# A change to a kernel

A Trainium2 kernel in Tile. Each change is traced through the code before it is run; then its result is given, and at the end why.

## The inputs

From the reference program:

~~~python
D_MODEL = 1024
BATCH = 1
SEQ = 256
DEPTH = 1
DEC_BATCH = 1
DEC_SEQ = 1024
PAST_LEN = 256
GRID_W = 64
HEAD_DIM = 64
GROUP_W = D_MODEL // 4
MIX_W = 4 * GROUP_W
LRU_W = GROUP_W
LRU_BLOCKS = 4
CONV_W = 4
LRU_C = 8.0
GQA_HEADS = GROUP_W // HEAD_DIM
GQA_KV = GQA_HEADS // 2
NAT_HEADS = GROUP_W // HEAD_DIM
NAT_WR = 8
NAT_WC = 16
RET_HEADS = GROUP_W // HEAD_DIM
RET_CHUNK = 128
D_FF = 11 * D_MODEL // 4
Q_BLOCK = 128
ROPE_BASE = 10000.0
EPS = 1e-6
NEG_INF = -1e30
N_MOD = 9
COL_WIDTHS = (LRU_W, LRU_W,
              GQA_HEADS * HEAD_DIM, GQA_KV * HEAD_DIM, GQA_KV * HEAD_DIM,
              GROUP_W, GROUP_W, GROUP_W,
              GROUP_W, GROUP_W, GROUP_W, GROUP_W)
IN_COLS = 2 * LRU_W + (GQA_HEADS + 2 * GQA_KV) * HEAD_DIM + 3 * GROUP_W + 4 * GROUP_W
kernel_name = 'hybrid_diffusion_prefix_trunk_step'
f32 = jnp.float32
_first_inputs = setup_inputs
_narrow_inputs = setup_inputs
~~~

The reference program's inputs, by name, type and shape:

~~~text
x_prompt: float32 [1, 256, 1024]
x_sample: float32 [1, 1024, 1024]
cache_b_k: float32 [1, 1, 256, 2, 64]
cache_b_v: float32 [1, 1, 256, 2, 64]
cache_c_k: float32 [1, 1, 256, 4, 64]
cache_c_v: float32 [1, 1, 256, 4, 64]
state_lru: float32 [1, 1, 2, 256]
state_ret: float32 [1, 1, 2, 4, 64, 64]
c: float32 [1, 1024]
c_ctx: float32 [1024]
w_mod: float32 [1, 1024, 9216]
b_mod: float32 [1, 9216]
norm_g: float32 [1, 3, 1024]
ffn_w_in: float32 [1, 2, 1024, 5632]
ffn_w_out: float32 [1, 2, 2816, 1024]
w_in: float32 [1, 1024, 2816]
w_out: float32 [1, 1024, 1024]
conv_w: float32 [1, 4, 256]
conv_b: float32 [1, 256]
lru_w_r: float32 [1, 2, 4, 64, 64]
lru_b_r: float32 [1, 2, 256]
lru_w_i: float32 [1, 2, 4, 64, 64]
lru_b_i: float32 [1, 2, 256]
lru_lambda: float32 [1, 2, 256]
gqa_qn: float32 [1, 64]
gqa_kn: float32 [1, 64]
nat_qn: float32 [1, 64]
nat_kn: float32 [1, 64]
nat_bias: float32 [1, 4, 15, 31]
ret_decay: float32 [1, 2, 4]
ret_gn: float32 [1, 256]
~~~

## The kernel

This version passes the check below. Parts that the changes do not touch are left out, as marked.

~~~python
from contextlib import ExitStack
import numpy as np
import concourse.bass as bass
import concourse.tile as tile
from concourse import mybir
from concourse._compat import with_exitstack
F32 = mybir.dt.float32
F32R = mybir.dt.float32r
AF = mybir.ActivationFunctionType
ALU = mybir.AluOpType
AX = mybir.AxisListType
PSUM = bass.MemoryType.PSUM
DRAM = bass.MemoryType.DRAM
P = 128
D = 1024
KT = 8
NLAT = 1024
NCTX = 256
T = NLAT + NCTX
FF = 2816
NFF = FF // P
EPS = 1e-6
CHUNKS = [(0, 512), (512, 512), (1024, 256)]
W5 = 1288
CO = NLAT + 3
KR0 = [0, 0, 0, 2, 4, 6, 8, 8]
SM_FIELDS = [
    ("norm_g", 24), ("bmod", 72), ("conv_w", 8), ("conv_b", 2), ("b_r", 4), ("b_i", 4),
    ("lam", 4), ("decay", 8), ("st_lru", 4), ("gn", 2), ("pos", 4),
]
SM = {}
_o = 0
for _n, _w in SM_FIELDS:
    SM[_n] = (_o, _w)
    _o += _w
NSM = _o
def tok_chunk(t):
    return (t // 4, (t % 4) * P)
@with_exitstack
def trunk_kernel(ctx: ExitStack, tc: tile.TileContext, I: dict, O: dict):
    nc = tc.nc
    V, S, G, TE = nc.vector, nc.scalar, nc.gpsimd, nc.tensor
    def pool(**kw):
        return ctx.enter_context(tc.tile_pool(**kw))
    cp = pool(name="cp", bufs=1)
    hp = pool(name="hp", bufs=1)
    m2 = pool(name="m2", bufs=5)
    rp = pool(name="rp", bufs=2)
    dp = pool(name="dp", bufs=1, space=DRAM)
    def opened(**kw):
        cm = tc.tile_pool(**kw)
        return cm, cm.__enter__()
    def closed(cm):
        cm.__exit__(None, None, None)
    wp_cm, wp = opened(name="wp", bufs=1, side="right")
    wm_cm, wm = opened(name="wm", bufs=2, side="right")
    t5_cm, t5 = opened(name="t5", bufs=12)
    def T5(dt=F32, name="t5t"):
        return t5.tile([P, W5], dt, name=name, tag="t5")
    def M2(dt=F32, name="m2t"):
        return m2.tile([P, 512], dt, name=name, tag="m2")
    ident = cp.tile([P, P], F32, name="ident")
    identr = cp.tile([P, P], F32R, name="identr")
    ones = cp.tile([P, P], F32, name="ones")
    small = cp.tile([P, NSM], F32, name="small")
    eps = cp.tile([P, 1], F32, name="eps")
    cs32 = cp.tile([P, KT, 32], F32, name="cs32")
    modT = cp.tile([P, 9, KT, 2], F32, name="modT")
    scl = cp.tile([P, 3, KT, 2], F32, name="scl")
    def smv(name, i=0, n=1):
        o, w = SM[name]
        return small[:, o + i:o + i + n]
    def load_split(src, n=1024):
        raw = wp.tile([P, 1024], F32, name="raw", tag="raw", bufs=2)
        hi = wp.tile([P, 1024], F32R, name="whi", tag="whi", bufs=4)
        lo = wp.tile([P, 1024], F32R, name="wlo", tag="wlo", bufs=4)
        with tc.high_priority():
            nc.sync.dma_start(raw[:, :n], src)
            S.copy(hi[:, :n], raw[:, :n])
            V.tensor_tensor(lo[:, :n], raw[:, :n], hi[:, :n].bitcast(F32), ALU.subtract)
        return hi, lo
    def split(hi, lo, src):
        S.copy(hi, src)
        V.tensor_tensor(lo, src, hi.bitcast(F32), ALU.subtract)
    x = [None] * KT
    nc.sync.dma_start(small, I["small"])
    cv = M2(name="cv")
    nc.sync.dma_start(cv[:, :16], I["cvec"])
    for d in range(KT):
        x[d] = T5(name=f"x{d}")
    for c, (t0, n) in enumerate(CHUNKS[:1]):
        for d in range(KT):
            nc.sync.dma_start(x[d][:, t0:t0 + n], I["xT"][:, d, t0:t0 + n])
    nc.sync.dma_start(ident, I["ident"])
    V.tensor_copy(identr, ident)
    V.memset(ones, 1.0)
    V.memset(eps, EPS)
    V.memset(cs32, 0.0)
    S.activation(cs32[:, :, 0:2], cv[:, :16].rearrange("p (k v) -> p k v", v=2), AF.Silu)
    psA = tc.tile_pool(name="psA", bufs=1, space=PSUM)
    pA = psA.__enter__()
    def PG(name="pg"):
        return pA.tile([P, 512], F32, name=name, tag="g", bufs=4)
    def PT_(dt=F32, name="ptb"):
        return pA.tile([P, 512], dt, name=name, tag="t", bufs=4)
    def mod_section(s):
        ps = PT_(name="mps")
        for k in range(KT):
            w = wm.tile([P, 1024], F32, name="wmt", tag="wmt")
            nc.sync.dma_start(w, I["wmod"][s, k])
            for c in range(4):
                TE.matmul(ps[32 * c:32 * c + 32, 0:256], cs32[:, k, :], w[:, c * 256:(c + 1) * 256],
                          start=(k == 0), stop=(k == KT - 1))
        msb = M2(name="msb")
        S.copy(msb[:, 0:256], ps[:, 0:256])
        pt = PT_(name="mpt")
        for hf in range(2):
            TE.transpose(pt[:, hf * P:(hf + 1) * P], msb[:, hf * P:(hf + 1) * P], ident)
        o, _ = SM["bmod"]
        bm = small[:, o + 8 * s:o + 8 * s + 8].rearrange("p (c h) -> p h c", h=2)
        for hf in range(2):
            V.tensor_tensor(
                modT[:, s].rearrange("p (c h) v -> p h c v", h=2)[:, hf],
                pt[:, hf * P:(hf + 1) * P].rearrange("p (c r) -> p c r", r=32)[:, :, 0:2],
                bm[:, hf, :, None].to_broadcast([P, 4, 2]), ALU.add)
        if s % 3 == 1:
            n = s // 3
            V.scalar_tensor_tensor(
                scl[:, n].rearrange("p k v -> p (k v)"), modT[:, s].rearrange("p k v -> p (k v)"), 1.0,
                scl[:, n].rearrange("p k v -> p (k v)"), ALU.add, ALU.mult)
        if s in (2, 8):
            V.tensor_scalar(modT[:, s], modT[:, s], 0.5, None, ALU.mult)
    V.tensor_copy(scl.rearrange("p n k v -> p (n k) v"),
                  smv("norm_g", 0, 24)[:, :, None].to_broadcast([P, 24, 2]))
    mod_section(0)
    mod_section(1)
    for c, (t0, n) in enumerate(CHUNKS):
        if c:
            for d in range(KT):
                nc.sync.dma_start(x[d][:, t0:t0 + n], I["xT"][:, d, t0:t0 + n])
    def norm_chunk(n, hh, hl, c):
        t0, w = CHUNKS[c]
        nb = w // P
        v = 1 if c == 2 else 0
        acc = [None, None]
        for d in range(KT):
            sq = M2(name="sq")
            S.activation(sq[:, :w], x[d][:, t0:t0 + w], AF.Square)
            i = 0 if d < 6 else 1
            if acc[i] is None:
                acc[i] = sq
            else:
                (G if i == 0 else V).tensor_tensor(acc[i][:, :w], acc[i][:, :w], sq[:, :w], ALU.add)
        st = PT_(name="nst")
        for tb in range(nb):
            for i in range(2):
                TE.matmul(st[:, tb:tb + 1], acc[i][:, tb * P:(tb + 1) * P], ones[:, 0:1],
                          start=(i == 0), stop=(i == 1))
        rt = rp.tile([P, 4], F32, name="rt", tag="rt")
        S.activation(rt[:, :nb], st[:, :nb], AF.Sqrt, bias=eps, scale=1.0 / D)
        V.reciprocal(rt[:, :nb], rt[:, :nb])
        rs = PT_(name="nrs")
        for tb in range(nb):
            dg = rp.tile([P, P], F32, name="dg", tag="dg")
            V.tensor_scalar(dg, ident, rt[:, tb:tb + 1], None, ALU.mult)
            TE.matmul(rs[:, tb * P:(tb + 1) * P], ones, dg, start=True, stop=True)
        for d in range(KT):
            t = M2(name="nt")
            V.scalar_tensor_tensor(t[:, :w], x[d][:, t0:t0 + w], scl[:, n, d, v:v + 1], rs[:, :w],
                                   ALU.mult, ALU.mult)
            S.activation(hh[c][:, d, :], t[:, :w], AF.Identity, bias=modT[:, 3 * n, d, v:v + 1])
            V.scalar_tensor_tensor(hl[c][:, d, :], t[:, :w], modT[:, 3 * n, d, v:v + 1],
                                   hh[c][:, d, :].bitcast(F32), ALU.add, ALU.subtract)
    def new_h():
        hh = [hp.tile([P, KT, w], F32R, name=f"hh{c}", tag=f"hh{c}") for c, (_, w) in enumerate(CHUNKS)]
        hl = [hp.tile([P, KT, w], F32R, name=f"hl{c}", tag=f"hl{c}") for c, (_, w) in enumerate(CHUNKS)]
        return hh, hl
    def gemm_fm(ps, whi, wlo, hh, hl, c):
        w = CHUNKS[c][1]
        for k in range(KT):
            ws = slice(k * P, (k + 1) * P)
            TE.matmul(ps[:, :w], whi[:, ws], hh[c][:, k, :], start=(k == 0), stop=False)
            TE.matmul(ps[:, :w], whi[:, ws], hl[c][:, k, :], start=False, stop=False)
            TE.matmul(ps[:, :w], wlo[:, ws], hh[c][:, k, :], start=False, stop=(k == KT - 1))
    BL = 2
    def ffn(n, gate, hh, hl, after_block=None, done=None):
        nb = NFF // BL
        for b in range(nb):
            js = [b * BL + jj for jj in range(BL)]
            wab, us = {}, {}
            def fetch(j):
                wab[j] = (load_split(I["w1"][n, j, 0]), load_split(I["w1"][n, j, 1]))
                us[j] = (T5(F32R, "uh"), T5(F32R, "ul"))
            def unit(j, c):
                t0, w = CHUNKS[c]
                pa, pb = PG("pa"), PG("pb")
                gemm_fm(pa, *wab[j][0], hh, hl, c)
                gemm_fm(pb, *wab[j][1], hh, hl, c)
                s = M2(name="silu")
                S.activation(s[:, :w], pa[:, :w], AF.Silu)
                u = M2(name="u")
                V.tensor_tensor(u[:, :w], s[:, :w], pb[:, :w], ALU.mult)
                uh, ul = us[j]
                split(uh[:, t0:t0 + w], ul[:, t0:t0 + w], u[:, :w])
            if b == 0:
                for j in js:
                    fetch(j)
                for c in range(3):
                    for j in js:
                        unit(j, c)
            else:
                for j in js:
                    fetch(j)
                    for c in range(3):
                        unit(j, c)
            wo = {j: load_split(I["w2"][n, j]) for j in js}
            if after_block:
                after_block(b)
            for c, (t0, w) in enumerate(CHUNKS):
                v = 1 if c == 2 else 0
                for d in range(KT):
                    po = PG("po")
                    ds_ = slice(d * P, (d + 1) * P)
                    for j in js:
                        uh, ul = us[j]
                        hi, lo = wo[j]
                        uhc, ulc = uh[:, t0:t0 + w], ul[:, t0:t0 + w]
                        TE.matmul(po[:, :w], hi[:, ds_], uhc, start=(j == js[0]), stop=False)
                        TE.matmul(po[:, :w], hi[:, ds_], ulc, start=False, stop=False)
                        TE.matmul(po[:, :w], lo[:, ds_], uhc, start=False, stop=(j == js[-1]))
                    V.scalar_tensor_tensor(x[d][:, t0:t0 + w], po[:, :w], modT[:, gate, d, v:v + 1],
                                           x[d][:, t0:t0 + w], ALU.mult, ALU.add)
                if b == nb - 1:
                    done(c)
    hh, hl = new_h()
    for c in range(3):
        norm_chunk(0, hh, hl, c)
    order = [2, 3, 4, 5, 6, 7, 8]
    lo_, _ = SM["lam"]
    vv = small[:, lo_:lo_ + 12]
    tiny = cp.tile([P, 10, 12], F32, name="tiny")
    nl = tiny[:, 7, 0:4]
    pl = tiny[:, 8, 0:4]
    lg = tiny[:, 9, 0:8]
    xi = cp.tile([P, 2, 4], F32, name="xi")
    zeta = cp.tile([P, 2, 4], F32, name="zeta")
    g128 = cp.tile([P, 8], F32, name="g128")
    Mt = cp.tile([P, 4, P], F32, name="Mt")
    def tables():
        ab, z, sden, s1, s2, acc, spv = (tiny[:, i] for i in range(7))
        V.scalar_tensor_tensor(ab, vv, -1.0, vv, ALU.mult, ALU.max)
        S.activation(z, ab, AF.Exp, scale=-1.0)
        V.tensor_scalar(sden, z, 2.0, None, ALU.add)
        V.reciprocal(sden, sden)
        V.tensor_tensor(s1, z, sden, ALU.mult)
        V.tensor_tensor(s2, s1, s1, ALU.mult)
        V.tensor_scalar(acc, s2, 2.0 / 17, 2.0 / 15, ALU.mult, ALU.add)
        for m in (13, 11, 9, 7, 5, 3, 1):
            V.tensor_tensor(acc, acc, s2, ALU.mult)
            V.tensor_scalar(acc, acc, 2.0 / m, None, ALU.add)
        V.tensor_tensor(acc, acc, s1, ALU.mult)
        V.tensor_scalar(spv, vv, -1.0, 0.0, ALU.mult, ALU.max)
        V.tensor_tensor(spv, spv, acc, ALU.add)
        V.tensor_scalar(nl, spv[:, 0:4], -8.0, None, ALU.mult)
        V.tensor_scalar(pl, spv[:, 0:4], 8.0, None, ALU.mult)
        V.tensor_scalar(lg, spv[:, 4:12], -1.0, None, ALU.mult)
        for dr in range(2):
            S.activation(xi[:, dr], lg[:, 4 * dr:4 * dr + 4], AF.Exp, scale=smv("pos", dr))
            S.activation(zeta[:, dr], lg[:, 4 * dr:4 * dr + 4], AF.Exp, scale=smv("pos", 2 + dr))
        S.activation(g128, lg, AF.Exp, scale=128.0)
        V.tensor_scalar(zeta, zeta, 0.125, None, ALU.mult)
        rtab = M2(name="rtab")
        nc.sync.dma_start(rtab, I["rtab"])
        mtmp = M2(name="mtmp")
        for h in range(4):
            S.activation(Mt[:, h], rtab[:, 0:128], AF.Exp, scale=lg[:, h:h + 1])
            S.activation(mtmp[:, 0:128], rtab[:, 128:256], AF.Exp, scale=lg[:, 4 + h:5 + h])
            V.tensor_tensor(Mt[:, h], Mt[:, h], rtab[:, 256:384], ALU.mult)
            V.tensor_tensor(mtmp[:, 0:128], mtmp[:, 0:128], rtab[:, 384:512], ALU.mult)
            V.tensor_tensor(Mt[:, h], Mt[:, h], mtmp[:, 0:128], ALU.add)
    def after(b):
        if b < len(order):
            mod_section(order[b])
        if b == len(order):
            tables()
    xs = dp.tile([KT, P, T], F32, name="xs")
    h2 = {}
    def done1(c):
        t0, w = CHUNKS[c]
        if not h2:
            h2[0] = new_h()
        norm_chunk(1, *h2[0], c)
        for d in range(KT):
            nc.sync.dma_start(xs[d][:, t0:t0 + w], x[d][:, t0:t0 + w])
    ffn(0, 2, hh, hl, after_block=after, done=done1)
    hh, hl = h2[0]
    closed(t5_cm)
    closed(wm_cm)
    sp_cm, sp = opened(name="sp", bufs=4)
    t5_cm, t5 = opened(name="t5m", bufs=10)
    xa, ga = [None] * 2, [None] * 2
    wA = [load_split(I["wfm"][i]) for i in range(4)]
    for f in range(2):
        xa[f] = T5(name=f"xa{f}")
        V.memset(xa[f][:, 0:2], 0.0)
        V.memset(xa[f][:, 1026:1029], 0.0)
        V.memset(xa[f][:, 1285:1286], 0.0)
        ga[f] = T5(name=f"ga{f}")
    for c, (t0, n) in enumerate(CHUNKS):
        for i in (0, 2, 1, 3):
            ps = PG("pa_")
            gemm_fm(ps, *wA[i], hh, hl, c)
            f = i % 2
            if i < 2:
                o = t0 + 2 if c < 2 else 1029
                S.copy(xa[f][:, o:o + n], ps[:, :n])
            else:
                o = t0 if c < 2 else CO
                S.copy(ga[f][:, o:o + n], ps[:, :n])
    W = CO + NCTX
    SEG = [(0, 512), (512, 512), (CO, 256)]
    hfin = sp.tile([P, 2, 2], F32, name="hfin", bufs=1)
    ya = [None] * 2
    def a_process(f):
        gw = wpool_g[f]
        xc = T5(name="xc")
        cw, _ = SM["conv_w"]
        V.tensor_scalar(xc[:, :W], xa[f][:, 0:W], small[:, cw + 4 * f:cw + 4 * f + 1], None, ALU.mult)
        for i in range(1, 4):
            V.scalar_tensor_tensor(xc[:, :W], xa[f][:, i:i + W], small[:, cw + 4 * f + i:cw + 4 * f + i + 1],
                                   xc[:, :W], ALU.mult, ALU.add)
        V.tensor_scalar(xc[:, :W], xc[:, :W], smv("conv_b", f), None, ALU.add)
        rr, ii = [None] * 2, [None] * 2
        for dr in range(2):
            rr[dr], ii[dr] = T5(name="rr"), T5(name="ii")
            for gi, dst, bn in ((0, rr[dr], "b_r"), (1, ii[dr], "b_i")):
                V.memset(dst[:, NLAT:CO], 0.0)
                for (o, n) in SEG:
                    ps = PG("pgate")
                    TE.matmul(ps[:, :n], gw[:, (2 * gi + dr) * P:(2 * gi + dr + 1) * P], xc[:, o:o + n],
                              start=True, stop=True)
                    S.activation(dst[:, o:o + n], ps[:, :n], AF.Sigmoid, bias=smv(bn, 2 * dr + f))
        tt = [None] * 2
        for dr in range(2):
            q = 2 * dr + f
            tt[dr] = T5(name="tt")
            V.tensor_tensor(ii[dr][:, :W], ii[dr][:, :W], xc[:, :W], ALU.mult)
            S.activation(tt[dr][:, :W], rr[dr][:, :W], AF.Tanh, scale=pl[:, q:q + 1])
            S.activation(rr[dr][:, :W], rr[dr][:, :W], AF.Exp, scale=nl[:, q:q + 1])
            for (o, n) in ((0, 512), (512, 515), (CO, 256)):
                n = min(n, 512)
                a2 = M2(name="a2")
                G.tensor_tensor(a2[:, :n], rr[dr][:, o:o + n], rr[dr][:, o:o + n], ALU.mult)
                V.scalar_tensor_tensor(tt[dr][:, o:o + n], a2[:, :n], 1.0, tt[dr][:, o:o + n], ALU.add, ALU.mult)
        for dr in range(2):
            S.activation(tt[dr][:, :W], tt[dr][:, :W], AF.Sqrt)
            V.tensor_tensor(ii[dr][:, :W], ii[dr][:, :W], tt[dr][:, :W], ALU.mult)
            for (o, n, ini) in ((0, NLAT, smv("st_lru", 2 * dr + f)), (CO, NCTX, 0.0)):
                sl = slice(o, o + n) if dr == 0 else slice(o + n - 1, o - 1 if o else None, -1)
                V.tensor_tensor_scan(tt[dr][:, sl], rr[dr][:, sl], ii[dr][:, sl], ini, ALU.mult, ALU.add)
        S.activation(ga[f][:, :NLAT], ga[f][:, :NLAT], AF.Gelu_apprx_tanh)
        S.activation(ga[f][:, CO:W], ga[f][:, CO:W], AF.Gelu_apprx_tanh)
# ... lines 363 to 365 left out
        for (o, n) in ((0, NLAT), (CO, NCTX)):
            G.tensor_tensor(tt[0][:, o:o + n], tt[0][:, o:o + n], tt[1][:, o:o + n], ALU.add)
            V.tensor_tensor(y[:, o:o + n], y[:, o:o + n], tt[0][:, o:o + n], ALU.mult)
        ya[f] = y
    gwt = sp.tile([P, 1024], F32, name="gwt", bufs=1)
    nc.sync.dma_start(gwt.rearrange("p (f n) -> p f n", f=2), I["gw"].rearrange("f p n -> p f n"))
    wpool_g = [gwt[:, 0:512], gwt[:, 512:1024]]
    def gemm_tm(ps, wts, nk, n, t):
        c, o = tok_chunk(t)
        for k in range(KT):
            hi, lo = wts[k // nk]
            ks = slice((k % nk) * n, (k % nk) * n + n)
            TE.matmul(ps[:, :n], hh[c][:, k, o:o + P], hi[:, ks], start=(k == 0), stop=False)
            TE.matmul(ps[:, :n], hl[c][:, k, o:o + P], hi[:, ks], start=False, stop=False)
            TE.matmul(ps[:, :n], hh[c][:, k, o:o + P], lo[:, ks], start=False, stop=(k == KT - 1))
    sfin = sp.tile([P, 4, 64], F32, name="sfin", bufs=1)
    yd = [None] * 2
    dsc = dp.tile([2, 10, P, 384], F32, name="dsc")
    gsc = dp.tile([2, P, T], F32, name="gsc")
    def d_gemm(p):
        w = load_split(I["wfm"][4 + p])
        for c, (t0, n) in enumerate(CHUNKS):
            ps = PG("pgd")
            gemm_fm(ps, *w, hh, hl, c)
            g = M2(name="graw")
            S.copy(g[:, :n], ps[:, :n])
            nc.sync.dma_start(gsc[p][:, t0:t0 + n], g[:, :n])
        wts = [load_split(I["wd"][p, kk], 768) for kk in range(4)]
        for t in range(10):
            ps = PG("pd")
            gemm_tm(ps, wts, 2, 384, t)
            r = M2(name="draw")
            (S.copy if t % 2 else V.tensor_copy)(r[:, :384], ps[:, :384])
            nc.sync.dma_start(dsc[p, t], r[:, :384])
    def d_load(p):
        gd, qt, kt, vt = T5(name="gd"), T5(name="dq"), T5(name="dk"), T5(name="dv")
        for i, dst in enumerate((qt, kt, vt)):
            nc.sync.dma_start(dst[:, :T].rearrange("p (t e) -> p t e", e=P),
                              dsc[p, :, :, i * P:(i + 1) * P].rearrange("t p e -> p t e"))
        nc.sync.dma_start(gd[:, :T], gsc[p])
        S.activation(gd[:, :T], gd[:, :T], AF.Silu)
        return gd, qt, kt, vt
    def d_process(p, gd, qt, kt, vt):
        osb = T5(name="dosb")
        Sb = T5(name="dstate")[:, :1280].rearrange("p (e t d) -> p e t d", e=2, d=64)
        Sst = [Sb[:, 0], Sb[:, 1]]
        for e in range(2):
# ... lines 413 to 421 left out
            for t in range(10):
                kz = sp.tile([P, 2, 64], F32, name="kz", tag="kz", bufs=3)
                ksl = kt[:, t * P + 64 * e:t * P + 64 * e + 64]
                for dr in range(2):
                    G.tensor_scalar(kz[:, dr], ksl, zeta[:, dr, h:h + 1], None, ALU.mult)
                dst = up[:, t * 64:(t + 1) * 64] if t < 8 else upc[:, (t - 8) * 64:(t - 7) * 64]
                TE.matmul(dst, kz.rearrange("p a b -> p (a b)"), vt[:, t * P + 64 * e:t * P + 64 * e + 64],
                          start=True, stop=True)
            def step(out, prev, u, sl, dr):
                V.scalar_tensor_tensor(out, prev, g128[sl, 4 * dr + h:4 * dr + h + 1], u, ALU.mult, ALU.add)
            f_, b_ = slice(0, 64), slice(64, 128)
            for i in range(7):
# ... lines 434 to 440 left out
        for t in range(10):
# ... lines 442 to 444 left out
            qx = sp.tile([P, 2, 2, 64], F32, name="qx", tag="qx", bufs=2)
            TE.transpose(po[:, 128:256], qt[:, ts_], ident)
            TE.transpose(po[:, 256:384], kt[:, ts_], ident)
            qkT = sp.tile([P, 2, P], F32, name="qkT", tag="qkT", bufs=2)
            S.copy(qkT.rearrange("p a b -> p (a b)"), po[:, 128:384])
            for e in range(2):
                h = 2 * p + e
                es = slice(64 * e, 64 * e + 64)
                sT = psS[:, 0:P] if e == 0 else po[:, 384:512]
                TE.matmul(sT, qkT[es, 1], qkT[es, 0], start=True, stop=True)
                for dr in range(2):
# ... lines 456 to 458 left out
            sm = sp.tile([P, 2, P], F32, name="smk", tag="smk", bufs=2)
            V.tensor_tensor(sm[:, 0], psS[:, 0:P], Mt[:, 2 * p], ALU.mult)
            V.tensor_tensor(sm[:, 1], po[:, 384:512], Mt[:, 2 * p + 1], ALU.mult)
            qxT = sp.tile([P, 2, P], F32, name="qxT", tag="qxT", bufs=2)
# ... lines 463 to 468 left out
        stt = sp.tile([P, 20, 6], F32, name="bst", tag="bst", bufs=1)
        mv = sp.tile([P, 20, 2], F32, name="bmv", tag="bmv", bufs=1)
# ... lines 471 to 475 left out
        rs = sp.tile([P, 20], F32, name="brs", tag="brs", bufs=1)
        S.activation(rs, mv[:, :, 1], AF.Sqrt, bias=eps)
        V.reciprocal(rs, rs)
        V.tensor_tensor(ov, ov, mv[:, :, 0:1].to_broadcast([P, 20, 64]), ALU.subtract)
        V.tensor_tensor(ov, ov, rs[:, :, None].to_broadcast([P, 20, 64]), ALU.mult)
        for t0 in range(0, 10, 4):
            n = min(4, 10 - t0)
# ... lines 483 to 485 left out
            sl = slice(t0 * P, (t0 + n) * P)
            V.scalar_tensor_tensor(gd[:, sl], pt[:, :n * P], smv("gn", p), gd[:, sl], ALU.mult, ALU.mult)
        yd[p] = gd
    bwq = sp.tile([P, 6, 64], F32, name="bwq", bufs=1)
    cwq = sp.tile([P, 8, 64], F32, name="cwq", bufs=1)
# ... lines 491 to 494 left out
    def head_norm(raw, nh, wq):
        sq = M2(name="hsq")
        n = nh * 64
        G.tensor_tensor(sq[:, :n], raw[:, :n], raw[:, :n], ALU.mult)
        ss = sp.tile([P, 8], F32, name="hss", tag="hss")
        V.tensor_reduce(ss[:, :nh], sq[:, :n].rearrange("p (h e) -> p h e", e=64), AX.X, ALU.add)
        S.activation(ss[:, :nh], ss[:, :nh], AF.Sqrt, bias=eps, scale=1.0 / 64)
        V.reciprocal(ss[:, :nh], ss[:, :nh])
        rv = raw[:, :n].rearrange("p (h e) -> p h e", e=64)
        V.tensor_tensor(rv, rv, ss[:, :nh, None].to_broadcast([P, nh, 64]), ALU.mult)
        V.tensor_tensor(rv, rv, wq[:, :nh], ALU.mult)
    csc = dp.tile([10, P, 768], F32, name="csc")
    bsc = dp.tile([10, P, 512], F32, name="bsc")
    def c_gemm():
        wts = [load_split(I["wc"][kk]) for kk in range(4)]
        for t in range(10):
            ps = PG("pc_")
            gemm_tm(ps, wts, 2, 512, t)
            raw = M2(name="craw")
            S.copy(raw, ps)
            head_norm(raw, 8, cwq)
            nc.sync.dma_start(csc[t][:, 0:512], raw)
            if t >= 8:
                nc.sync.dma_start(O["ck"][(t - 8) * P:(t - 7) * P, :], raw[:, 256:512])
        wts = [load_split(I["wcv"][kk]) for kk in range(2)]
        for t in range(10):
            ps = PG("pcv")
            gemm_tm(ps, wts, 4, 256, t)
            raw = M2(name="cvraw")
            V.tensor_copy(raw[:, 0:256], ps[:, 0:256])
            nc.sync.dma_start(csc[t][:, 512:768], raw[:, 0:256])
            if t >= 8:
                nc.sync.dma_start(O["cv"][(t - 8) * P:(t - 7) * P, :], raw[:, 0:256])
    def b_gemm():
        wts = [load_split(I["wb"][kk]) for kk in range(4)]
        for t in range(10):
            ps = PG("pb_")
            gemm_tm(ps, wts, 2, 512, t)
            raw = M2(name="braw")
            S.copy(raw, ps)
            head_norm(raw, 6, bwq)
            if t < 8:
                rope = sp.tile([P, 2, 32, 2], F32, name="rope", tag="rope", bufs=2)
                nc.sync.dma_start(rope.rearrange("p a f two -> p (a f two)"), I["rope"][:, t * P:(t + 1) * P])
                rv = raw[:, :384].rearrange("p (h f two) -> p h f two", h=6, two=2)
                t2 = M2(name="rt2")
                t2v = t2[:, :384].rearrange("p (h f two) -> p h f two", h=6, two=2)
# ... lines 542 to 570 left out
    psB = tc.tile_pool(name="psB", bufs=1, space=PSUM)
    pB = psB.__enter__()
    ap_cm, ap = opened(name="ap", bufs=2)
    def PS2():
        return pB.tile([P, 1024], F32, name="ps2", tag="s2", bufs=2)
    def PS1():
        return pB.tile([P, 2, 256], F32, name="ps1", tag="s1", bufs=1)
    def PTB(dt=F32):
        return pB.tile([P, 512], dt, name="ptb2", tag="t", bufs=2)
    def PY():
        return pB.tile([P, P], F32, name="py", tag="y", bufs=1)
    def load_q(src, t, pr):
        q = ap.tile([P, P], F32, name="qld", tag="qld", bufs=3)
        nc.sync.dma_start(q, src[t][:, pr * P:(pr + 1) * P])
        qv = q.rearrange("p (h e) -> p h e", e=64)
        q3 = ap.tile([P, 2, 3, 64], F32R, name="q3", tag="q3", bufs=2)
# ... lines 587 to 589 left out
        qT = ap.tile([P, 2, 2, P], F32R, name="qT", tag="qT", bufs=2)
# ... lines 591 to 597 left out
    def qk(out, qT, e, kap):
        TE.matmul(out, qT[:, e, 0], kap, start=True, stop=False)
        TE.matmul(out, qT[:, e, 1], kap, start=False, stop=True)
    def pv(grp, pr, t, probs, vtiles):
        c, o = tok_chunk(t)
        py = PY()
        pts = []
        for e in range(2):
            vt = vtiles(e)
            pT = ap.tile([P, T], F32, name="pT", tag="pT", bufs=3)
# ... lines 608 to 631 left out
    def softmax_tail(probs, sums, n):
        rs = ap.tile([P, 2], F32, name="rsm", tag="rsm")
        V.tensor_reduce(rs, sums, AX.X, ALU.add)
        V.reciprocal(rs, rs)
        for e in range(2):
            V.tensor_scalar(probs[e][:, :n], probs[e][:, :n], rs[:, e:e + 1], None, ALU.mult)
    def new_probs():
        return [ap.tile([P, T], F32, name="prob", tag="prob", bufs=4) for _ in range(2)]
    def k_to_T(k_ap, nkv, dst):
        kd = M2(F32R, "kd").rearrange("p (h a e) -> p h a e", h=4, a=2)
        split(kd[:, :nkv, 0], kd[:, :nkv, 1], k_ap)
        pt = PTB(F32R)
        for kv in range(nkv):
            TE.transpose(pt[:, kv * P:(kv + 1) * P], kd[:, kv].rearrange("p a b -> p (a b)"), identr)
        for kv in range(nkv):
            (S.copy if kv % 2 else V.tensor_copy)(dst(kv), pt[:, kv * P:(kv + 1) * P].bitcast(F32))
    def load_k(src, nkv, lat, cxt, t):
        kr = M2(name="kr")
        nc.sync.dma_start(kr[:, 0:64 * nkv], src[t][:, 256:256 + 64 * nkv])
        if t >= 8:
            dst = lambda h: cxt[:, h * 256 + (t - 8) * P:h * 256 + (t - 7) * P]
        else:
            dst = lambda h: lat[h][:, t * P:(t + 1) * P]
        k_to_T(kr[:, 0:64 * nkv].rearrange("p (h e) -> p h e", e=64), nkv, dst)
    def cache_keys(src, lat, h):
        kc = M2(name="kcache")
        nc.sync.dma_start(kc[:, 0:256], src[h])
        S.copy(lat[h][0:64, NLAT:T], kc[0:64, 0:256])
        kh = M2(F32R, "kch")
        S.copy(kh[64:128, 0:256], kc[64:128, 0:256])
        V.tensor_tensor(lat[h][64:128, NLAT:T], kc[64:128, 0:256], kh[64:128, 0:256].bitcast(F32), ALU.subtract)
    bkC = ap.tile([P, 512], F32R, name="bkC", bufs=1)
    bkT = [ap.tile([P, T], F32R, name=f"bkT{h}", bufs=1) for h in range(2)]
    bv = ap.tile([P, T], F32, name="bv", bufs=1)
    bvc = ap.tile([P, 2, P], F32, name="bvc", bufs=1)
    ckC = ap.tile([P, 1024], F32R, name="ckC", bufs=1)
    cvv = [ap.tile([P, T], F32, name=f"cvv{p}", bufs=1) for p in range(2)]
    ckT = [ap.tile([P, T], F32R, name=f"ckT{h}", bufs=1) for h in range(4)]
    cvc = ap.tile([P, 2, 256], F32, name="cvc", bufs=1)
    class Ctx:
        def __init__(self, grp, src, t, pr, kT, vap):
            self.grp, self.src, self.t, self.pr, self.kT, self.vap = grp, src, t, pr, kT, vap
        def prep(self):
            self.qT = load_q(self.src, self.t, self.pr)
        def front(self):
            s1 = PS1()
            for e in range(2):
                qk(s1[:, e], self.qT, e, self.kT(2 * self.pr + e))
            nm = ap.tile([P, 2], F32, name="nm", tag="nm")
            V.tensor_reduce(nm, s1, AX.X, ALU.max, negate=True)
            sums = ap.tile([P, 2, 1], F32, name="sums1", tag="sums1")
            self.probs = new_probs()
            for e in range(2):
                S.activation(self.probs[e][:, :256], s1[:, e], AF.Exp, bias=nm[:, e:e + 1], accum_out=sums[:, e])
            softmax_tail(self.probs, sums, 256)
        def back(self):
            pv(self.grp, self.pr, self.t, self.probs,
               lambda e: [(i * P, P, self.vap(2 * self.pr + e, i)) for i in range(2)])
    class Gqa:
        def __init__(self, t, pr):
            self.t, self.pr = t, pr
        def prep(self):
            self.qT = load_q(bsc, self.t, self.pr)
        def front(self):
# ... lines 696 to 699 left out
            nm1 = ap.tile([P, 2], F32, name="nm1", tag="nm1")
            V.tensor_reduce(nm1, s1, AX.X, ALU.max, negate=True)
            nm2 = ap.tile([P, 2], F32, name="nm2", tag="nm2")
            nm = ap.tile([P, 2], F32, name="nmb", tag="nmb")
            sums = ap.tile([P, 2, 2], F32, name="sums2", tag="sums2")
# ... lines 705 to 714 left out
        def back(self):
            pr = self.pr
            pv(1, pr, self.t, self.probs,
               lambda e: [(i * P, P, bv[:, i * P + 64 * pr:i * P + 64 * pr + 64]) for i in range(8)]
               + [(NLAT + i * P, P, bvc[:, i, 64 * pr:64 * pr + 64]) for i in range(2)])
    bias_of = {}
    def load_bias(pr):
        bi = ap.tile([P, 1152], F32, name="bint", tag="bint", bufs=1)
        be = []
        for e in range(2):
            b = ap.tile([P, 896], F32, name="bedge", tag="bedge", bufs=2)
            nc.sync.dma_start(b, I["bedge"][2 * pr + e])
            nc.sync.dma_start(bi[:, e * 576:(e + 1) * 576], I["bint"][2 * pr + e])
            be.append(b)
        bias_of[pr] = (bi, be)
    class Nat:
        def __init__(self, pr, i):
            self.pr, self.i = pr, i
            self.kr0 = KR0[i]
            self.nrow = 9 if 2 <= i <= 5 else 8
        def prep(self):
            if self.i == 0:
                load_bias(self.pr)
            self.qT = load_q(csc, self.i, self.pr)
        def front(self):
# ... lines 740 to 744 left out
            mx = ap.tile([P, 2, 2], F32, name="mx", tag="mx")
            nm = ap.tile([P, 2], F32, name="nmc", tag="nmc")
            sums = ap.tile([P, 2, 2], F32, name="sums3", tag="sums3")
            for e in range(2):
# ... lines 749 to 754 left out
                if nrow == 9:
                    bias = bi[:, e * 576:(e + 1) * 576]
                else:
                    j0 = kr0 - 2 * i + 7
                    bias = be[e][:, (j0 - 1) * 64:(j0 - 1) * 64 + 512]
                V.tensor_tensor_reduce(probs[e][:, 0:nk], s[:, 0:nk], bias, 1.0, -3.0e38, ALU.add, ALU.max,
                                       mx[:, e, 0:1])
                V.tensor_reduce(mx[:, e, 1:2], s[:, nk:n], AX.X, ALU.max)
# ... lines 763 to 771 left out
            def vt(e):
                out = []
                for r in range(0, nrow - 1, 2):
                    tt_ = (kr0 + r) // 2
                    out.append((r * 64, P, cvv[pr][:, tt_ * P + 64 * e:tt_ * P + 64 * e + 64]))
                for a in range(2):
                    out.append((nk + a * P, P, cvc[:, a, pr * P + 64 * e:pr * P + 64 * e + 64]))
                if nrow == 9:
                    tt_ = (kr0 + 8) // 2
                    out.append((512, 64, cvv[pr][:64, tt_ * P + 64 * e:tt_ * P + 64 * e + 64]))
                return out
# ... lines 783 to 790 left out
    units += [Ctx(1, bsc, t, pr, lambda h: bkC[:, (h // 2) * 256:(h // 2) * 256 + 256],
                  lambda h, i: bv[:, (8 + i) * P + 64 * (h // 2):(8 + i) * P + 64 * (h // 2) + 64])
              for t in (8, 9) for pr in range(2)]
    nB = len(units)
    units += [Nat(pr, i) for pr in range(2) for i in range(8)]
    units += [Ctx(2, csc, t, pr, lambda h: ckC[:, h * 256:h * 256 + 256],
                  lambda h, i: cvv[h // 2][:, (8 + i) * P + 64 * (h % 2):(8 + i) * P + 64 * (h % 2) + 64])
              for t in (8, 9) for pr in range(2)]
    def c_v():
        for pr in range(2):
            nc.sync.dma_start(cvv[pr].rearrange("p (t e) -> p t e", e=P),
                              csc[:, :, 512 + pr * P:512 + (pr + 1) * P].rearrange("t p e -> p t e"))
        nc.sync.dma_start(cvc, I["cvc"])
    side = [c_v]
    side += [lambda t=t: load_k(csc, 4, ckT, ckC, t) for t in range(10)]
    side += [lambda h=h: cache_keys(I["ckT"], ckT, h) for h in range(4)]
    units[0].prep()
    units[1].prep()
    units[0].front()
    for n in range(len(units)):
        if n + 2 < len(units):
            units[n + 2].prep()
        if n + 1 < len(units):
            units[n + 1].front()
        units[n].back()
        if n >= 1 and side:
            side.pop(0)()
        if n == nB - 3:
            while side:
                side.pop(0)()
    closed(ap_cm)
    psB.__exit__(None, None, None)
    psA = tc.tile_pool(name="psC", bufs=1, space=PSUM)
    pA = psA.__enter__()
    wp_cm, wp = opened(name="wp2", bufs=1, side="right")
    t5_cm, t5 = opened(name="t5b", bufs=12)
    h3 = {}
    def wo_unit(d, w, c):
        t0, n = CHUNKS[c]
        v = 1 if c == 2 else 0
        ps = PG("pwo")
        gemm_fm(ps, *w, yh, yl, c)
        V.scalar_tensor_tensor(x[d][:, t0:t0 + n], ps[:, :n], modT[:, 5, d, v:v + 1],
                               x[d][:, t0:t0 + n], ALU.mult, ALU.add)
    for d in range(KT):
        x[d] = T5(name=f"xr{d}")
        nc.sync.dma_start(x[d][:, :T], xs[d])
    for d in range(4):
# ... lines 839 to 842 left out
    for c in range(3):
        for d in range(4, 8):
            wo_unit(d, ws[d - 4], c)
        if not h3:
            h3[0] = new_h()
        norm_chunk(2, *h3[0], c)
    hh, hl = h3[0]
    def done2(c):
        t0, w = CHUNKS[c]
        for d in range(KT):
            nc.sync.dma_start(O["yT"][:, d, t0:t0 + w], x[d][:, t0:t0 + w])
    ffn(1, 8, hh, hl, done=done2)
    closed(t5_cm)
    closed(wp_cm)
    psA.__exit__(None, None, None)
def _pack(inp):
    a = {k: np.ascontiguousarray(np.asarray(v)) for k, v in inp.items()}
    f = np.float32
    C = np.ascontiguousarray
    out = {}
    xx = np.concatenate([a["x_sample"][0], a["x_prompt"][0]], axis=0)
    out["xT"] = C(xx.T.reshape(KT, P, T).transpose(1, 0, 2))
    cv = np.stack([a["c"][0], a["c_ctx"]], axis=-1)
    out["cvec"] = C(cv.reshape(KT, P, 2).transpose(1, 0, 2).reshape(P, 16))
    out["wmod"] = C(a["w_mod"][0].reshape(KT, P, 9, D).transpose(2, 0, 1, 3))
    out["w1"] = C(a["ffn_w_in"][0].reshape(2, KT, P, 2, NFF, P).transpose(0, 4, 3, 2, 1, 5).reshape(2, NFF, 2, P, D))
    out["w2"] = C(a["ffn_w_out"][0].reshape(2, NFF, P, D))
    w = a["w_in"][0]
    def cols(cs, nk):
        n = len(cs)
        return C(w[:, cs].reshape(KT // nk, nk, P, n).transpose(0, 2, 1, 3).reshape(KT // nk, P, nk * n))
    r = np.arange
    out["wfm"] = np.stack([cols(r(o, o + P), 8)[0] for o in (0, 128, 256, 384, 2560, 2688)])
    out["wd"] = np.stack([cols(np.concatenate([r(o + P * p, o + P * p + P) for o in (1792, 2048, 2304)]), 2)
                          for p in range(2)])
    out["wb"] = cols(r(512, 1024), 2)
    out["wc"] = cols(r(1024, 1536), 2)
    out["wcv"] = cols(r(1536, 1792), 4)
    out["wo"] = C(a["w_out"][0].reshape(KT, P, KT, P).transpose(2, 1, 0, 3).reshape(KT, P, D))
    pos = r(P).astype(f)[:, None]
    bc = lambda v: np.broadcast_to(np.asarray(v).reshape(1, -1), (P, np.asarray(v).size))
    ft = lambda v: np.asarray(v).reshape(-1, P).T
    sm = {
        "norm_g": ft(a["norm_g"][0]),
        "bmod": ft(a["b_mod"][0]),
        "conv_w": a["conv_w"][0].reshape(4, 2, P).transpose(2, 1, 0).reshape(P, 8),
        "conv_b": ft(a["conv_b"][0]),
        "b_r": ft(a["lru_b_r"][0]),
# ... lines 891 to 894 left out
        "gn": ft(a["ret_gn"][0]),
        "pos": np.concatenate([pos + 1, 128 - pos, 127 - pos, pos], axis=1),
    }
    out["small"] = C(np.concatenate([sm[n].astype(f) for n, _ in SM_FIELDS], axis=1))
    out["ident"] = np.eye(P, dtype=f)
    i, j = r(P)[None, :], r(P)[:, None]
    out["rtab"] = C(np.concatenate([np.maximum(i - j, 0), np.maximum(j - i, 0), 0.125 * (i >= j), 0.125 * (j >= i)],
                                   axis=1).astype(f))
    gw = np.zeros((2, P, 2, 2, P), f)
    for gi, nm in enumerate(("lru_w_r", "lru_w_i")):
        for dr in range(2):
            for b in range(4):
                o = 64 * (b % 2)
                gw[b // 2, o:o + 64, gi, dr, o:o + 64] = a[nm][0, dr, b]
    out["gw"] = gw.reshape(2, P, 512)
    out["st_ret"] = a["state_ret"][0, 0]
    hb = lambda v, n: np.broadcast_to(v[None, None, :], (P, n, 64))
    out["bwq"] = C(np.concatenate([hb(a["gqa_qn"][0], 4), hb(a["gqa_kn"][0], 2)], axis=1))
    out["cwq"] = C(np.concatenate([hb(a["nat_qn"][0], 4), hb(a["nat_kn"][0], 4)], axis=1))
    t = r(NLAT)
    inv = (f(10000.0) ** (-r(16, dtype=f) / f(16))).astype(f)
    ang = np.concatenate([(t // 64).astype(f)[:, None] * inv, (t % 64).astype(f)[:, None] * inv], axis=-1)
    co, si = np.cos(ang).astype(f), np.sin(ang).astype(f)
    rp = np.concatenate([np.stack([co, co], -1).reshape(NLAT, 64), np.stack([-si, si], -1).reshape(NLAT, 64)], axis=1)
    out["rope"] = C(rp.reshape(8, P, P).transpose(1, 0, 2).reshape(P, 1024))
    def kdup(k):
        kt = k.transpose(1, 2, 0)
        return C(np.concatenate([kt, kt], axis=1))
    out["bkT"] = kdup(a["cache_b_k"][0, 0])
    out["ckT"] = kdup(a["cache_c_k"][0, 0])
    out["bvc"] = C(a["cache_b_v"][0, 0].reshape(2, P, P).transpose(1, 0, 2))
    out["cvc"] = C(a["cache_c_v"][0, 0].reshape(2, P, 256).transpose(1, 0, 2))
    q, k = r(64)[:, None], r(64)[None, :]
    cs = np.clip(q - 8, 0, 48)
# ... lines 929 to 933 left out
    def blk(jt, jb):
        top = full[:, jt] if jt is not None else neg
        bot = full[:, jb] if jb is not None else neg
        return np.concatenate([top, bot], axis=1)
    out["bedge"] = C(np.concatenate([blk(jj, jj - 1) for jj in range(1, 15)], axis=2))
    out["bint"] = C(np.concatenate([blk(jj if jj < 11 else None, jj - 1 if jj > 3 else None)
                                    for jj in range(3, 12)], axis=2))
    return out
_OUTS = {
    "yT": (P, KT, T), "bk": (NCTX, P), "bv": (NCTX, P), "ck": (NCTX, 256), "cv": (NCTX, 256),
    "lru": (P, 2, 2), "ret": (P, 4, 64),
}
def _unpack(o):
    y = o["yT"].transpose(2, 1, 0).reshape(T, D)
    c = np.ascontiguousarray
    return (
        c(y[NLAT:][None]), c(y[:NLAT][None]),
        o["bk"].reshape(1, 1, NCTX, 2, 64), o["bv"].reshape(1, 1, NCTX, 2, 64),
        o["ck"].reshape(1, 1, NCTX, 4, 64), o["cv"].reshape(1, 1, NCTX, 4, 64),
        c(o["lru"].transpose(1, 2, 0).reshape(1, 1, 2, 256)),
        c(o["ret"].reshape(2, 64, 4, 64).transpose(0, 2, 1, 3)[None, None]),
    )
def kernel(**inputs):
# ... lines 957 to 960 left out
    for name, arr in _pack(inputs).items():
        arrays[f"in_{name}"] = arr
        ins[name] = nc.dram_tensor(f"in_{name}", arr.shape, mybir.dt.from_np(arr.dtype), kind="ExternalInput").ap()
    for name, shape in _OUTS.items():
        outs[name] = nc.dram_tensor(f"out_{name}", shape, F32, kind="ExternalOutput").ap()
    with tile.TileContext(nc) as tc:
        trunk_kernel(tc, ins, outs)
    r = run_bass_kernel_spmd(nc, [arrays], core_ids=[0])
    return _unpack({n: r.results[0][f"out_{n}"] for n in _OUTS})
~~~

## The check

Each version is built for the chip and then run in the instruction-level simulator with its race detector on. The run must end, and the outputs must be finite and agree with the reference within bounds. A version can fail by a data race, a semaphore race, a deadlock, NaN or inf, wrong values, a read of memory that it has not written, or a refusal by the build. The simulator fills memory that was never written with NaN and refuses most reads of bytes that still belong to an earlier tile. Tile gives a tile its slot at its first write; tiles of one tag take their slots in the order in which the code first writes them, while other ready work may be reordered; a deadlock over slots is found when the kernel is built.

## Change 1, to the kernel above

~~~diff
--- before.py
+++ after.py
@@ -23,6 +23,7 @@
 CHUNKS = [(0, 512), (512, 512), (1024, 256)]
 W5 = 1288
 CO = NLAT + 3
+AHEAD = 400
 KR0 = [0, 0, 0, 2, 4, 6, 8, 8]
 SM_FIELDS = [
     ("norm_g", 24), ("bmod", 72), ("conv_w", 8), ("conv_b", 2), ("b_r", 4), ("b_i", 4),
@@ -53,7 +54,7 @@
     def closed(cm):
         cm.__exit__(None, None, None)
     wp_cm, wp = opened(name="wp", bufs=1, side="right")
-    wm_cm, wm = opened(name="wm", bufs=2, side="right")
+    cb_cm, cbp = opened(name="cbp", bufs=1, side="right")
     t5_cm, t5 = opened(name="t5", bufs=12)
     def T5(dt=F32, name="t5t"):
         return t5.tile([P, W5], dt, name=name, tag="t5")
@@ -74,7 +75,7 @@
         raw = wp.tile([P, 1024], F32, name="raw", tag="raw", bufs=2)
         hi = wp.tile([P, 1024], F32R, name="whi", tag="whi", bufs=4)
         lo = wp.tile([P, 1024], F32R, name="wlo", tag="wlo", bufs=4)
-        with tc.high_priority():
+        with tc.high_priority(offset=AHEAD):
             nc.sync.dma_start(raw[:, :n], src)
             S.copy(hi[:, :n], raw[:, :n])
             V.tensor_tensor(lo[:, :n], raw[:, :n], hi[:, :n].bitcast(F32), ALU.subtract)
@@ -106,7 +107,8 @@
     def mod_section(s):
         ps = PT_(name="mps")
         for k in range(KT):
-            w = wm.tile([P, 1024], F32, name="wmt", tag="wmt")
+            tag = ("raw", "whi", "wlo")[k % 3] if s < 2 else "raw"
+            w = wp.tile([P, 1024], F32, name="wmt", tag=tag, bufs=2 if tag == "raw" else 4)
             nc.sync.dma_start(w, I["wmod"][s, k])
             for c in range(4):
                 TE.matmul(ps[32 * c:32 * c + 32, 0:256], cs32[:, k, :], w[:, c * 256:(c + 1) * 256],
@@ -123,6 +125,8 @@
                 modT[:, s].rearrange("p (c h) v -> p h c v", h=2)[:, hf],
                 pt[:, hf * P:(hf + 1) * P].rearrange("p (c r) -> p c r", r=32)[:, :, 0:2],
                 bm[:, hf, :, None].to_broadcast([P, 4, 2]), ALU.add)
+        mod_finish(s)
+    def mod_finish(s):
         if s % 3 == 1:
             n = s // 3
             V.scalar_tensor_tensor(
@@ -130,6 +134,16 @@
                 scl[:, n].rearrange("p k v -> p (k v)"), ALU.add, ALU.mult)
         if s in (2, 8):
             V.tensor_scalar(modT[:, s], modT[:, s], 0.5, None, ALU.mult)
+    cb = cbp.tile([P, 2, D], F32, name="cb")
+    def mod_section_dve(s, f):
+        w = wp.tile([P, D], F32, name="wmt", tag="raw", bufs=2)
+        nc.sync.dma_start(w, I["wmodT"][s - 3, f])
+        for v in range(2):
+            junk = T5(name="junk")
+            V.tensor_tensor_reduce(junk[:, :D], w, cb[:, v], 1.0, 0.0, ALU.mult, ALU.add, modT[:, s, f, v:v + 1])
+        V.tensor_tensor(modT[:, s, f], modT[:, s, f], smv("bmod", 8 * s + f).to_broadcast([P, 2]), ALU.add)
+        if f == KT - 1:
+            mod_finish(s)
     V.tensor_copy(scl.rearrange("p n k v -> p (n k) v"),
                   smv("norm_g", 0, 24)[:, :, None].to_broadcast([P, 24, 2]))
     mod_section(0)
@@ -183,7 +197,7 @@
             TE.matmul(ps[:, :w], whi[:, ws], hl[c][:, k, :], start=False, stop=False)
             TE.matmul(ps[:, :w], wlo[:, ws], hh[c][:, k, :], start=False, stop=(k == KT - 1))
     BL = 2
-    def ffn(n, gate, hh, hl, after_block=None, done=None):
+    def ffn(n, gate, hh, hl, after_block=None, done=None, after_unit=None):
         nb = NFF // BL
         for b in range(nb):
             js = [b * BL + jj for jj in range(BL)]
@@ -202,6 +216,8 @@
                 V.tensor_tensor(u[:, :w], s[:, :w], pb[:, :w], ALU.mult)
                 uh, ul = us[j]
                 split(uh[:, t0:t0 + w], ul[:, t0:t0 + w], u[:, :w])
+                if after_unit:
+                    after_unit()
             if b == 0:
                 for j in js:
                     fetch(j)
@@ -235,7 +251,9 @@
     hh, hl = new_h()
     for c in range(3):
         norm_chunk(0, hh, hl, c)
-    order = [2, 3, 4, 5, 6, 7, 8]
+    nc.sync.dma_start(cb.rearrange("p v k -> p (v k)"), I["cb"])
+    S.activation(cb, cb, AF.Silu)
+    mods = [(sec, f) for sec in range(3, 9) for f in range(KT)]
     lo_, _ = SM["lam"]
     vv = small[:, lo_:lo_ + 12]
     tiny = cp.tile([P, 10, 12], F32, name="tiny")
@@ -279,10 +297,13 @@
             V.tensor_tensor(mtmp[:, 0:128], mtmp[:, 0:128], rtab[:, 384:512], ALU.mult)
             V.tensor_tensor(Mt[:, h], Mt[:, h], mtmp[:, 0:128], ALU.add)
     def after(b):
-        if b < len(order):
-            mod_section(order[b])
-        if b == len(order):
+        if b == 0:
+            mod_section(2)
+        if b == 2:
             tables()
+    def after_unit():
+        if mods:
+            mod_section_dve(*mods.pop(0))
     xs = dp.tile([KT, P, T], F32, name="xs")
     h2 = {}
     def done1(c):
@@ -292,10 +313,11 @@
         norm_chunk(1, *h2[0], c)
         for d in range(KT):
             nc.sync.dma_start(xs[d][:, t0:t0 + w], x[d][:, t0:t0 + w])
-    ffn(0, 2, hh, hl, after_block=after, done=done1)
+    ffn(0, 2, hh, hl, after_block=after, done=done1, after_unit=after_unit)
+    assert not mods
     hh, hl = h2[0]
     closed(t5_cm)
-    closed(wm_cm)
+    closed(cb_cm)
     sp_cm, sp = opened(name="sp", bufs=4)
     t5_cm, t5 = opened(name="t5m", bufs=10)
     xa, ga = [None] * 2, [None] * 2
@@ -864,7 +886,10 @@
     out["xT"] = C(xx.T.reshape(KT, P, T).transpose(1, 0, 2))
     cv = np.stack([a["c"][0], a["c_ctx"]], axis=-1)
     out["cvec"] = C(cv.reshape(KT, P, 2).transpose(1, 0, 2).reshape(P, 16))
-    out["wmod"] = C(a["w_mod"][0].reshape(KT, P, 9, D).transpose(2, 0, 1, 3))
+    wm = a["w_mod"][0].reshape(KT, P, 9, D).transpose(2, 0, 1, 3)
+    out["wmod"] = C(wm[:3])
+    out["wmodT"] = C(wm[3:].reshape(6, D, KT, P).transpose(0, 2, 3, 1))
+    out["cb"] = C(np.broadcast_to(np.concatenate([a["c"][0], a["c_ctx"]])[None], (P, 2 * D)))
     out["w1"] = C(a["ffn_w_in"][0].reshape(2, KT, P, 2, NFF, P).transpose(0, 4, 3, 2, 1, 5).reshape(2, NFF, 2, P, D))
     out["w2"] = C(a["ffn_w_out"][0].reshape(2, NFF, P, D))
     w = a["w_in"][0]
~~~

### Trace

1. The diff, in order.
   - `AHEAD = 400`, passed as `tc.high_priority(offset=AHEAD)` in `load_split`.
   - Pool `wm` (tag `wmt`, 2 bufs of 4 KiB) goes; pool `cbp` (1 buf) comes on the same side.
   - `mod_section` takes `w` from `wp` under tags `raw`, `whi`, `wlo` for s < 2, else `raw` only.
   - `mod_finish` is split out of `mod_section`.
   - New `cb` [P,2,1024] and `mod_section_dve`: one `raw` tile, two `junk` tiles of tag `t5`, writing `modT[:, s, f, v]`.
   - `ffn` gains `after_unit`, called at the end of each `unit`.
   - `cb` is loaded and passed through Silu; `mods` holds 48 pairs.
   - `after` runs section 2 at b=0 and `tables` at b=2.
   - `assert not mods`; `closed(cb_cm)` replaces `closed(wm_cm)`.
   - `_pack`: `wmod` is cut to 3 sections; `wmodT` and `cb` are added.

2. Space. `wm` held 2 x 1024 x 4 = 8192 bytes per partition. `cb` holds 2 x 1024 x 4 = 8192. The balance is zero. The `raw`, `whi` and `wlo` tags are already [P,1024] of 4-byte elements, so the borrowed tiles do not enlarge a slot, and the `bufs` values 2 and 4 match those in `load_split`.

3. Host layout. `wm` after the transpose is [9, KT, P, D]. `wm[3:].reshape(6, D, KT, P).transpose(0, 2, 3, 1)` gives [6, KT, P, D]: row p of block f holds output column f*128+p over all 1024 inputs. Merging KT and P gives input index k*128+p, the order of the flat `c` vector in `cb`. `cb` is [P, 2048], first `c`, then `c_ctx`, matching v=0 and v=1. `I["wmodT"][s - 3, f]` covers s=3..8. The values are right.

4. Operands. `V.tensor_tensor_reduce(junk, w, cb[:, v], 1.0, 0.0, ALU.mult, ALU.add, modT[...])` has the argument order of the printed Nat call. Both inputs are in SBUF starting at partition 0, so the different-quadrant hang condition on VectorE in the Trainium skill is not met. `cb` is written by the DMA and the Silu before any `after_unit` in code order.

5. Count of `mods`. Each block has 2 x 3 = 6 units and there are 11 blocks, so 66 calls against 48 entries. The list empties at the end of block 7; the assert holds, and `modT[:, 3]`, `modT[:, 4]` and `scl[:, 1]` exist in code order before `done1` in block 10. Section 2 is still traced before block 0's `po` loop. `mod_finish` runs after f=7 for each later section, so sections 4, 7 and 8 keep their final adjustments. Data flow closes.

6. Slots of tag `t5` during the first ffn. The pool has `bufs=12`. `x[0..7]` take 8 slots at their loads and are read and updated to the end of the ffn, so 4 remain. `us[j] = (T5(F32R, "uh"), T5(F32R, "ul"))` makes 2 per j, and `BL = 2`, so a block's own tiles need exactly those 4. Question: where do the `junk` tiles go?

7. Block 0 by hand; here the loop is c outer, j inner. First writes in code order:
   - unit(0, c0): `uh0` and `ul0` take two slots (10 of 12 held).
   - `after_unit` 1: `junk`, `junk` take the last two. Each has no reader after its reduction, so each frees when that ends.
   - unit(1, c0): `uh1` and `ul1` take the freed two; 12 of 12 held by 8 `x` and 4 `us`.
   - `after_unit` 2: `junk` needs a slot, and none is free.

8. Question: can a slot become free by other work running ahead of that junk? `x` cannot be released, since each chunk is updated in every block. `uh0`, `ul0`, `uh1`, `ul1` are released only after block 0's matmuls `TE.matmul(po[:, :w], hi[:, ds_], uhc, ...)` for all three chunks. The remaining units (0,c1), (1,c1), (0,c2), (1,c2) need no new `t5` slot, because they write other columns of the same `us` tiles, and can be scheduled past the stalled reduction. So the question reduces to whether `wo` can be loaded.

9. Slots of tag `raw`, 2 bufs. First writes in code order in block 0: four from the two `fetch` calls, then one `w` in each of `after_unit` 1 to 6, then two from `wo = {j: load_split(I["w2"][n, j]) for j in js}`, then eight in `mod_section(2)`.
   - The fetch tiles free after their hi and lo computations. `whi` and `wlo` have 4 bufs; the four pairs of block 0 fill them once sections 0 and 1 have released theirs.
   - `w` of `after_unit` 1 frees once its two reductions end.
   - `w` of `after_unit` 2 is loaded and waits for its reduction, hence for a `junk` slot.
   - `w` of `after_unit` 3 takes the other `raw` slot and waits likewise.
   - `w` of `after_unit` 4 finds both occupied. The `raw` tiles of the `w2` loads come behind `after_unit` 4, 5 and 6 in the tag's order, so they never get a slot.

10. Question: does `high_priority(offset=AHEAD)` let the `w2` loads pass? Priority orders ready work, but tiles of one tag are first written in the order of the code, and the `w2` tiles are later than the `w` tiles of `after_unit` 2 to 6. Raising their priority does not change that order. The cycle is complete: `junk` of `after_unit` 2 waits for `us`; `us` waits for the `po` matmuls; those wait for `wo`; `wo` waits for a `raw` slot; the `raw` slots wait for the reductions that need `junk`.

11. Had a slot been assigned already at `tile()`, the four `us` tiles would fill the pool before `after_unit` 1, so that reading gives the same cycle one call earlier.

12. Remaining places. `mod_section` for s < 2 runs before any `load_split`, each tile freeing after its four matmuls, so it makes progress. The left-out parts of `_pack` and the attention code do not bear on block 0.

13. Weighing. Layout, space, operands and counts close. The slot cycle in block 0 depends only on 12 `t5` slots, 2 `raw` slots and code order, so it is met on every schedule and is found while the kernel is being built. The forecast is a deadlock over slots, ahead of any numerical result.

Verdict before the run: it deadlocks (chance of passing: 4 in 100).

### Result

The version deadlocked.

~~~text
DeadlockException: Deadlock detected!
Tile junk_635 (needed by I-636, InstCustomDveAnt from kernel.py::143) is waiting for a slot of tag 't5' of pool 't5' (bufs=12); all of that tag's slots are held by uh_498, uh_512, ul_499, ul_513, x0_89, x1_90, x2_91, x3_92, x4_93, x5_94, x6_95, x7_96.
Tile wmt_759 (needed by I-760, InstDMACopy from kernel.py::140) is waiting for a slot of tag 'raw' of pool 'wp' (bufs=2); all of that tag's slots are held by wmt_633, wmt_696.
If the tiles on a line above must be live at the same time, raise bufs= for their tag or give some of them another tag.
  line 991, in kernel: with tile.TileContext(nc) as tc:
~~~

## Trying a fix

Steps 7 to 10 found this fault: `junk_635` is the `junk` of `after_unit` 2, facing eight `x` and four `uh`/`ul` tiles under `t5`'s bufs=12; `wmt_759` is the `w` of `after_unit` 4, with `raw` held by `wmt_633` and `wmt_696`. The scratch output needs a slot whose holders never wait for the `po` loop.

~~~diff
--- before.py
+++ after.py
@@ -140,5 +140,5 @@
         nc.sync.dma_start(w, I["wmodT"][s - 3, f])
         for v in range(2):
-            junk = T5(name="junk")
+            junk = wp.tile([P, D], F32, name="junk", tag="raw", bufs=2)
             V.tensor_tensor_reduce(junk[:, :D], w, cb[:, v], 1.0, 0.0, ALU.mult, ALU.add, modT[:, s, f, v:v + 1])
         V.tensor_tensor(modT[:, s, f], modT[:, s, f], smv("bmod", 8 * s + f).to_broadcast([P, 2]), ALU.add)
~~~

In code order each call now needs at most two `raw` slots: `w` and one `junk`, the second `junk` following the first. Earlier `raw` tiles are released by their splits, and the `w2` loads find both slots free. `t5` is left with 8 + 4 = 12, and no pool grows. The `raw` count is exactly 2 with no spare. The remaining risk is a value fault in the new reductions that the deadlock hid; layout and operands point against it. Chance of passing: 88 in 100.

The patched version passed the check.

The pass confirms that taking `junk` off `t5` ends the deadlock; the patched version was not run on a chip. It cures the fault, but `junk` now takes a `raw` slot that could hold the next load. "never wait for the `po` loop" is too broad: a later `fetch` can hold `raw` until the previous block's `po` matmuls free `whi` and `wlo`. That block is earlier in code order, so no cycle forms. No other place needs mending.

## Why change 1 failed

The deciding rule, given with the check, is that a tile takes its slot at its first write and that tiles of one tag are first written in code order. Before the change `t5` held only the `x` and `us` tiles in this `ffn`, exactly 12, and the `wmt` tiles had a tag of their own in pool `wm`, so in block 0 nothing queued ahead of the `w2` loads in `raw` waited for a `t5` slot.

On a chip. The build stops while the instructions are being ordered, so no program exists and nothing reaches a chip.

The trace in hindsight. Steps 7 to 10 decided it, and they hold.

Step 5's count also holds: 6 x 8 = 48 entries, 66 calls.

The result settles step 10's question: `high_priority(offset=AHEAD)` did not carry the `w2` loads past the queued `w` tiles. The deadlock said nothing about the layout of step 3 or the argument order of step 4; the patched version keeps both, and its pass supports them.

Step 11 is a hypothetical reading. Step 12 set the left-out lines aside, and no run pointed to them. No second fault showed.

To carry over. When a change adds a scratch tile to a tag, count the tag's long-lived holders at that point, and check whether their release needs a tile queued, in any tag, behind tiles that wait for the scratch tile.
